# Rescheduled start of the FFN down projection (first Strassen product's loads and matmul order) and hidden-block sums moved to VectorE

A Trainium2 kernel in Tile, reviewed for correctness before it was run.

## The reference

~~~python
import math, functools
import jax, jax.numpy as jnp
from jax import lax
import numpy as np
D_MODEL = 1024
BATCH = 1
SEQ = 1024
DEPTH = 1
DEC_BATCH = 8
DEC_SEQ = 1
PAST_LEN = 8192
PAGE_SIZE = 128
N_META = 16
D_MIX = D_MODEL
HG_WIDTH = D_MIX // 2
HG_HEAD_DIM = 128
HG_HEADS = HG_WIDTH // HG_HEAD_DIM
HG_CHUNK = 64
SSM_WIDTH = D_MIX - HG_WIDTH
SSM_HEAD_DIM = 64
SSM_HEADS = SSM_WIDTH // SSM_HEAD_DIM
SSM_GROUPS = 2
SSM_STATE = 128
SSM_CHUNK = 128
CONV_WIDTH = 4
CONV_DIM = SSM_WIDTH + 2 * SSM_GROUPS * SSM_STATE
D_FF = 2816
D_IN_PROJ = 4 * HG_WIDTH + SSM_WIDTH + CONV_DIM + SSM_HEADS
SPLITS = (HG_WIDTH, 2 * HG_WIDTH, 3 * HG_WIDTH, 4 * HG_WIDTH,
          4 * HG_WIDTH + SSM_WIDTH, 4 * HG_WIDTH + SSM_WIDTH + CONV_DIM)
EPS = 1e-6
kernel_name = 'hymba_hgrn2_mamba2_macaron_step'
def rmsnorm(x, w):
    xf = x.astype(jnp.float32)
    y = xf * lax.rsqrt(jnp.mean(xf * xf, axis=-1, keepdims=True) + EPS)
    return (y * w.astype(jnp.float32)).astype(x.dtype)
def swiglu(x, wg, wu, wd):
    return (jax.nn.silu(x @ wg) * (x @ wu)) @ wd
def forget_lower_bound(lb_logits, layer):
    return jnp.cumsum(jax.nn.softmax(lb_logits.astype(jnp.float32), axis=0), axis=0)[layer]
def hgrn2_chunked(q, k, v, logf, s0, chunk):
    bsz, seqlen, nh, _ = q.shape
    dv = v.shape[-1]
    n = seqlen // chunk
    def to_chunks(t):
        return jnp.moveaxis(t.reshape((bsz, n, chunk) + t.shape[2:]), 1, 0)
    causal = jnp.tril(jnp.ones((chunk, chunk), dtype=bool))[None, :, :, None, None]
    def step(s, inp):
        qc, kc, vc, lc = inp
        b = jnp.cumsum(lc, axis=1)
        decay = jnp.exp(jnp.where(causal, b[:, :, None] - b[:, None, :], -jnp.inf))
        scores = jnp.einsum('bthk,bshk,btshk->bhts', qc, kc, decay)
        o = (jnp.einsum('bhts,bshv->bthv', scores, vc)
             + jnp.einsum('bthk,bhkv->bthv', qc * jnp.exp(b), s))
        b_last = b[:, -1]
        s = (s * jnp.exp(b_last)[..., None]
             + jnp.einsum('bshk,bshv->bhkv', kc * jnp.exp(b_last[:, None] - b), vc))
        return s, o
    s, o = lax.scan(step, s0, (to_chunks(q), to_chunks(k), to_chunks(v), to_chunks(logf)))
    return jnp.moveaxis(o, 0, 1).reshape(bsz, seqlen, nh, dv), s
def ssd_chunked(x, dt, bm, cm, h0, chunk, a_neg):
    bsz, seqlen, nh, hp = x.shape
    ng, ns = bm.shape[2], bm.shape[3]
    rep = nh // ng
    n = seqlen // chunk
    def to_chunks(t):
        return jnp.moveaxis(t.reshape((bsz, n, chunk) + t.shape[2:]), 1, 0)
    causal = jnp.tril(jnp.ones((chunk, chunk), dtype=bool))
    a_g = a_neg.reshape(ng, rep)
    def step(h, inp):
        xc, dtc, bc, cc = inp
        cum = jnp.cumsum(dtc * a_g, axis=1)
        cum_t = jnp.moveaxis(cum, 1, -1)
        seg = jnp.exp(jnp.where(causal, cum_t[..., :, None] - cum_t[..., None, :], -jnp.inf))
        cb = jnp.einsum('btgn,bsgn->bgts', cc, bc)
        y = jnp.einsum('bgts,bgrts,bsgr,bsgrp->btgrp', cb, seg, dtc, xc)
        y = y + jnp.einsum('btgn,bgrpn,btgr->btgrp', cc, h, jnp.exp(cum))
        last = cum[:, -1]
        h = (h * jnp.exp(last)[..., None, None]
             + jnp.einsum('bsgn,bsgr,bsgrp->bgrpn', bc, dtc * jnp.exp(last[:, None] - cum), xc))
        return h, y
    xg = x.reshape(bsz, seqlen, ng, rep, hp)
    dtg = dt.reshape(bsz, seqlen, ng, rep)
    h, y = lax.scan(step, h0.reshape(bsz, ng, rep, hp, ns),
                    (to_chunks(xg), to_chunks(dtg), to_chunks(bm), to_chunks(cm)))
    return jnp.moveaxis(y, 0, 1).reshape(bsz, seqlen, nh, hp), h.reshape(bsz, nh, hp, ns)
def run_segments(scan_fn, chunk, segs, state, *seqs):
    outs = []
    off = 0
    for n in segs:
        o, state = scan_fn(*[s[:, off:off + n] for s in seqs], state, math.gcd(n, chunk))
        outs.append(o)
        off += n
    return jnp.concatenate(outs, axis=1), state
def causal_conv(xbc, buf, w, b):
    xp = jnp.concatenate([buf, xbc], axis=1)
    seqlen = xbc.shape[1]
    out = b + xp[:, 0:seqlen] * w[0]
    for j in range(1, CONV_WIDTH):
        out = out + xp[:, j:j + seqlen] * w[j]
    return jax.nn.silu(out), xp[:, xp.shape[1] - (CONV_WIDTH - 1):]
def decoder_layer(h, segs, s_hg, s_ssm, s_conv, lb, n1, w1g, w1u, w1d, nm, w_in, hg_norm,
                  conv_w, conv_b, dt_bias, a_log, d_skip, ssm_norm, w_out, n2, w2g, w2u, w2d):
    f32 = jnp.float32
    bsz, seqlen, _ = h.shape
    h = h + 0.5 * swiglu(rmsnorm(h, n1), w1g, w1u, w1d)
    u = rmsnorm(h, nm) @ w_in
    q, fz, iv, g, z, xbc, dt_raw = jnp.split(u, SPLITS, axis=-1)
    fz = fz.astype(f32)
    logf = jnp.log(lb + (1.0 - lb) * jax.nn.sigmoid(fz))
    kk = (1.0 - lb) * jax.nn.sigmoid(-fz)
    hg_shape = (bsz, seqlen, HG_HEADS, HG_HEAD_DIM)
    o_hg, s_hg = run_segments(hgrn2_chunked, HG_CHUNK, segs, s_hg.astype(f32),
                              jax.nn.silu(q.astype(f32)).reshape(hg_shape), kk.reshape(hg_shape),
                              iv.astype(f32).reshape(hg_shape), logf.reshape(hg_shape))
    o_hg = o_hg * lax.rsqrt(jnp.mean(o_hg * o_hg, axis=-1, keepdims=True) + EPS)
    o_hg = o_hg.reshape(bsz, seqlen, HG_WIDTH) * hg_norm.astype(f32) * jax.nn.silu(g.astype(f32))
    xbc_act, conv_buf = causal_conv(xbc.astype(f32), s_conv.astype(f32), conv_w.astype(f32), conv_b.astype(f32))
    xs, bm, cm = jnp.split(xbc_act, (SSM_WIDTH, SSM_WIDTH + SSM_GROUPS * SSM_STATE), axis=-1)
    xs = xs.reshape(bsz, seqlen, SSM_HEADS, SSM_HEAD_DIM)
    bm = bm.reshape(bsz, seqlen, SSM_GROUPS, SSM_STATE)
    cm = cm.reshape(bsz, seqlen, SSM_GROUPS, SSM_STATE)
    dt = jax.nn.softplus(dt_raw.astype(f32) + dt_bias.astype(f32))
    a_neg = -jnp.exp(a_log.astype(f32))
    y, s_ssm = run_segments(functools.partial(ssd_chunked, a_neg=a_neg), SSM_CHUNK, segs,
                            s_ssm.astype(f32), xs, dt, bm, cm)
    y = y + d_skip.astype(f32)[:, None] * xs
    yz = (y.reshape(bsz, seqlen, SSM_WIDTH) * jax.nn.silu(z.astype(f32))).reshape(bsz, seqlen, SSM_GROUPS, -1)
    yz = yz * lax.rsqrt(jnp.mean(yz * yz, axis=-1, keepdims=True) + EPS)
    yz = yz.reshape(bsz, seqlen, SSM_WIDTH) * ssm_norm.astype(f32)
    mix = jnp.concatenate([o_hg, yz], axis=-1).astype(h.dtype) @ w_out
    h = h + mix
    h = h + 0.5 * swiglu(rmsnorm(h, n2), w2g, w2u, w2d)
    return h, s_hg, s_ssm, conv_buf
def setup_inputs(seed: int = 0) -> dict:
    key = jax.random.key(seed)
    ks = jax.random.split(key, 32)
    f32 = jnp.float32
    def nrm(k, shape, scale):
        return scale * jax.random.normal(k, shape, f32)
    L = DEPTH
    dt0 = jnp.exp(jax.random.uniform(ks[20], (L, SSM_HEADS), f32, math.log(1e-3), math.log(1e-1)))
    return {
        'x_prompt': nrm(ks[0], (BATCH, SEQ, D_MODEL), 1.0),
        'x_sample': nrm(ks[1], (DEC_BATCH, DEC_SEQ, D_MODEL), 1.0),
        'state_hgrn': nrm(ks[2], (L, DEC_BATCH, HG_HEADS, HG_HEAD_DIM, HG_HEAD_DIM), 0.3),
        'state_ssm': nrm(ks[3], (L, DEC_BATCH, SSM_HEADS, SSM_HEAD_DIM, SSM_STATE), 0.1),
        'state_conv': nrm(ks[4], (L, DEC_BATCH, CONV_WIDTH - 1, CONV_DIM), 1.0),
        'meta_tokens': nrm(ks[5], (N_META, D_MODEL), 1.0),
        'lb_logits': nrm(ks[6], (L + 1, HG_WIDTH), 0.5),
        'norm_ffn1': 1.0 + nrm(ks[7], (L, D_MODEL), 0.02),
        'w_ffn1_gate': nrm(ks[8], (L, D_MODEL, D_FF), D_MODEL ** -0.5),
        'w_ffn1_up': nrm(ks[9], (L, D_MODEL, D_FF), D_MODEL ** -0.5),
        'w_ffn1_down': nrm(ks[10], (L, D_FF, D_MODEL), D_FF ** -0.5),
        'norm_mix': 1.0 + nrm(ks[11], (L, D_MODEL), 0.02),
        'w_in': nrm(ks[12], (L, D_MODEL, D_IN_PROJ), D_MODEL ** -0.5),
        'hg_norm': 1.0 + nrm(ks[13], (L, HG_WIDTH), 0.02),
        'conv_w': nrm(ks[14], (L, CONV_WIDTH, CONV_DIM), CONV_WIDTH ** -0.5),
        'conv_b': nrm(ks[15], (L, CONV_DIM), 0.01),
        'dt_bias': dt0 + jnp.log(-jnp.expm1(-dt0)),
        'a_log': jnp.log(jax.random.uniform(ks[21], (L, SSM_HEADS), f32, 1.0, 16.0)),
        'd_skip': 1.0 + nrm(ks[16], (L, SSM_HEADS), 0.1),
        'ssm_norm': 1.0 + nrm(ks[17], (L, SSM_WIDTH), 0.02),
        'w_out': nrm(ks[18], (L, D_MIX, D_MODEL), D_MIX ** -0.5),
        'norm_ffn2': 1.0 + nrm(ks[19], (L, D_MODEL), 0.02),
        'w_ffn2_gate': nrm(ks[22], (L, D_MODEL, D_FF), D_MODEL ** -0.5),
        'w_ffn2_up': nrm(ks[23], (L, D_MODEL, D_FF), D_MODEL ** -0.5),
        'w_ffn2_down': nrm(ks[24], (L, D_FF, D_MODEL), D_FF ** -0.5),
        'norm_final': 1.0 + nrm(ks[25], (D_MODEL,), 0.02),
    }
def reference(x_prompt, x_sample, state_hgrn, state_ssm, state_conv, meta_tokens, lb_logits,
              norm_ffn1, w_ffn1_gate, w_ffn1_up, w_ffn1_down, norm_mix, w_in, hg_norm, conv_w, conv_b,
              dt_bias, a_log, d_skip, ssm_norm, w_out, norm_ffn2, w_ffn2_gate, w_ffn2_up, w_ffn2_down,
              norm_final):
    f32 = jnp.float32
    bp, seq_p, _ = x_prompt.shape
    seq_s = x_sample.shape[1]
    meta = jnp.broadcast_to(meta_tokens.astype(x_prompt.dtype)[None], (bp, N_META, D_MODEL))
    hp = jnp.concatenate([meta, x_prompt], axis=1)
    hs = x_sample
    hg_p, ssm_p, conv_p, hg_s, ssm_s, conv_s = [], [], [], [], [], []
    for l in range(DEPTH):
        lb = forget_lower_bound(lb_logits, l)
        w = (norm_ffn1[l], w_ffn1_gate[l], w_ffn1_up[l], w_ffn1_down[l], norm_mix[l], w_in[l], hg_norm[l],
             conv_w[l], conv_b[l], dt_bias[l], a_log[l], d_skip[l], ssm_norm[l], w_out[l],
             norm_ffn2[l], w_ffn2_gate[l], w_ffn2_up[l], w_ffn2_down[l])
        hp, a, b, c = decoder_layer(
            hp, (N_META, seq_p),
            jnp.zeros((bp, HG_HEADS, HG_HEAD_DIM, HG_HEAD_DIM), f32),
            jnp.zeros((bp, SSM_HEADS, SSM_HEAD_DIM, SSM_STATE), f32),
            jnp.zeros((bp, CONV_WIDTH - 1, CONV_DIM), f32),
            lb, *w)
        hg_p.append(a)
        ssm_p.append(b)
        conv_p.append(c)
        hs, a, b, c = decoder_layer(hs, (seq_s,), state_hgrn[l], state_ssm[l], state_conv[l], lb, *w)
        hg_s.append(a)
        ssm_s.append(b)
        conv_s.append(c)
    y_prompt = rmsnorm(hp[:, N_META:], norm_final)
    y_sample = rmsnorm(hs, norm_final)
    dt_out = x_prompt.dtype
    hgrn_prompt = jnp.stack(hg_p).astype(dt_out)
    ssm_prompt = jnp.stack(ssm_p).astype(dt_out)
    conv_prompt = jnp.stack(conv_p).astype(dt_out)
    hgrn_sample = jnp.stack(hg_s).astype(dt_out)
    ssm_sample = jnp.stack(ssm_s).astype(dt_out)
    conv_sample = jnp.stack(conv_s).astype(dt_out)
    return (y_prompt, y_sample, hgrn_prompt, ssm_prompt, conv_prompt, hgrn_sample, ssm_sample, conv_sample)
_drawn_inputs = setup_inputs
def setup_inputs(seed=0):
    import zlib
    import numpy as np
    out = dict(_drawn_inputs(seed))
    spreads = {}
    factors = {'norm_ffn1': 4.262,
     'hg_norm': 8.0,
     'conv_b': 4.043,
     'ssm_norm': 5.452,
     'norm_ffn2': 8.0,
     'norm_final': 2.804}
    for name, (base, spread) in spreads.items():
        noise = np.random.default_rng([zlib.crc32(name.encode()), seed]).standard_normal(out[name].shape)
        drawn = base * np.exp(spread * noise) if base else spread * noise
        out[name] = __import__('jax').numpy.asarray(drawn.astype(out[name].dtype))
    for name, factor in factors.items():
        out[name] = (out[name] * factor).astype(out[name].dtype)
    return out
~~~

## The kernel before

This version produced NaN or inf:

~~~text
NonfiniteError: hd_2_108 has 33536 nan elements, 33.33333333333333%
~~~

Parts that the change does not touch are left out, as marked.

~~~python
import math
from contextlib import ExitStack
import concourse.bass as bass
import concourse.tile as tile
from concourse import mybir
from concourse.masks import make_identity
from concourse._compat import with_exitstack
F32 = mybir.dt.float32
F32R = mybir.dt.float32r
U8 = mybir.dt.uint8
AF = mybir.ActivationFunctionType
ALU = mybir.AluOpType
PSUM = bass.MemoryType.PSUM
DRAM = bass.MemoryType.DRAM
P = 128
D = 1024
KT = D // P
NM = 16
SEQ = 1024
TP = NM + SEQ
NS = 8
T = TP + NS
DFF = 2816
EPS = 1e-6
Q = T // 4
CHUNKS = [(0, 350), (350, 350), (700, 348)]
TO = T - NM
CHUNKS_O = [(NM, 344), (NM + 344, 344), (NM + 688, 344)]
CW = 350
SW = 1056
NH = 4
SLOTS = {"u": 30, "s": 8}
NC = 9
CT = [(128 * c, 128) for c in range(8)] + [(1024, 16)]
LEVELS = [1, 2, 4, 8, 16, 32, 64]
C_Q, C_F, C_I, C_G, C_Z, C_X, C_DT = 0, 512, 1024, 1536, 2048, 2560, 3584
# ... lines 37 to 55 left out
class Core:
    def __init__(self, ctx, tc):
# ... lines 58 to 60 left out
        self.const = ent(tc.tile_pool(name="const", bufs=1))
        self.wsp = ent(tc.tile_pool(name="wsp", bufs=6))
        self.tmp = ent(tc.tile_pool(name="tmp", bufs=2))
        self.sml = ent(tc.tile_pool(name="sml", bufs=2))
        self.mis = ent(tc.tile_pool(name="mis", bufs=4, space=PSUM))
        self.dram = ent(tc.tile_pool(name="dr", bufs=1, space=DRAM))
        self.big = ent(tc.tile_pool(name="big", bufs=1))
# ... lines 68 to 74 left out
    def banks(self, n):
        self.banks_.close()
        self.acc = self.banks_.enter_context(self.tc.tile_pool(name="acc", bufs=4 // n, space=PSUM))
# ... lines 78 to 89 left out
    def slot(self, tag, w=SW, dt=F32):
        t = self.big.tile([P, SW], dt, tag=tag, name=self.uid(tag), bufs=SLOTS[tag])
        return t[:, :w]
    def t(self, w=CW):
        t = self.tmp.tile([P, 2 * Q], F32, tag="t", name=self.uid("t"), bufs=9)
        return t[:, :w]
    def raw(self, w=512):
        t = self.tmp.tile([P, 512], F32, tag="r", name=self.uid("r"), bufs=8)
        return t[:, :w]
    def psum2(self):
        assert self.pairs
        return self.acc.tile([P, 2, 512], F32, tag="acc", name=self.uid("acc"))
    def psum(self):
        assert not self.pairs
        return self.acc.tile([P, 512], F32, tag="acc", name=self.uid("acc"))
    def psm(self):
        return self.mis.tile([P, 512], F32, tag="mis", name=self.uid("mis"))
    def pack(self, tag="s"):
        return Pack(self, tag)
    def ws(self, dt=F32R):
        return self.wsp.tile([P, 1024], dt, tag="ws", name=self.uid("ws"))
# ... lines 111 to 163 left out
class Norm:
# ... lines 165 to 173 left out
    def add(self, k, q):
        K = self.K
# ... lines 176 to 183 left out
    def begin(self, q, table=True):
        K = self.K
# ... lines 186 to 195 left out
    def begin_half(self, half):
        K = self.K
# ... lines 198 to 204 left out
        def newton():
# ... lines 206 to 209 left out
            out = self.spread.tile()[:, half * 2 * self.K.Q : half * 2 * self.K.Q + 2 * self.K.Q]
            nc.vector.scalar_tensor_tensor(out, l, 3.0 * 2.0 ** (-2.0 / 3.0), r, ALU.add, ALU.mult)
        self.newton[half, half] = newton
class Spread:
# ... lines 214 to 220 left out
    def quarter(self, q):
        return self.tile()[:, q * self.K.Q : q * self.K.Q + self.K.Q]
    def lanes(self, n, cs):
        return self.tile().rearrange("p (c n t) -> p n c t", c=2, n=2)[:, n, cs]
# ... lines 225 to 237 left out
ORDER = (1, 6, 2, 5, 7, 3, 4)
# ... lines 239 to 276 left out
class Fill:
# ... lines 278 to 283 left out
    def run(self):
        K = self.K
# ... lines 286 to 310 left out
class Steps:
# ... lines 312 to 314 left out
    def before(self, i, fn):
        self.at.setdefault(max(i, 0), []).append(fn)
    def add(self, mm, post=None):
        self.steps.append((mm, post))
    def run(self):
        for i, (mm, post) in enumerate(self.steps):
# ... lines 321 to 323 left out
            if post:
                post()
        for i in sorted(self.at):
            for fn in self.at[i]:
                fn()
class Left:
# ... lines 330 to 336 left out
    def sum_(self, p, over=None):
        x, y, op = {5: (7, 4, ALU.add), 6: (5, 1, ALU.subtract), 7: (1, 7, ALU.subtract), 3: (2, 6, ALU.subtract)}[p]
        if over:
            self.raw[p] = self.raw[over]
        if p not in self.raw:
            self.raw[p] = self.K.raw(self.n * P)
        self.K.nc.vector.tensor_tensor(self.raw[p], self.raw[x], self.raw[y], op)
# ... lines 344 to 349 left out
    def split(self, p):
        self.hi(p)
        self.lo(p)
    def plan(self, S, s0, late, sums, order=ORDER, at=range(0, 14, 2), sat=None):
        his = [i - 4 + late for i in at]
        for ps, ds, fn in (
            ((1, 7, 4, 2), (-10, -10, -9, -9) if sums == 2 else (-11, -11, -10, -10), self.load),
            ((5, 6, 7, 3), sat or [d + sums for d in (-7, -7, -6, -4 if sums == 2 else -5)], self.sum_),
            (order, his, self.hi),
            (order, [d + 1 for d in his], self.lo),
        ):
            for p, d in zip(ps, ds):
                S.before(s0 + d, lambda p=p, fn=fn: fn(p))
def product(K, ps, w, op, n, first, last, more=False):
    for k in range(n):
        ks = slice(k * K.Q, k * K.Q + K.Q)
        wh, wl = (w[:, o + k * P : o + k * P + P] for o in (0, 512))
        K.mm3(ps, wh, wl, op[0][:, ks], op[1][:, ks], first and k == 0, last and k == n - 1, more)
class Unit:
    def __init__(self, K, w, ops, n, post):
        self.K, self.w, self.ops, self.n, self.post = K, w, ops, n, post
        self.ps = {}
    def bank(self, p, cs, mis):
        b = {2: 1, 3: 5, 4: 7}.get(p, p)
        if (b, cs) not in self.ps:
            K = self.K
            if len(cs) == 2:
                self.ps[b, cs] = K.psum2()[:, :, :self.K.Q]
            else:
                self.ps[b, cs] = (K.psm() if mis and b == 7 else K.psum())[:, None, :self.K.Q]
        return self.ps[b, cs]
    def step(self, S, p, c, cs, mis=False):
        def mm():
            new = p in (1, 6, 5, 7)
            b = self.bank(p, cs, mis)
            product(self.K, b[:, cs.index(c)], self.w[p], self.ops[c][p], self.n, new, True, not new)
        S.add(mm, (lambda: self.post(p, slice(cs[0], cs[-1] + 1), self.bank(p, cs, mis))) if c == cs[-1] else None)
    def both(self, S):
        for p in ORDER:
# ... lines 389 to 392 left out
class Inner:
# ... lines 394 to 399 left out
    def operands(self, tiles):
# ... lines 401 to 407 left out
        def cast(p, src):
            if p not in self.op:
                o = K.slot("s", K.T, F32R)
                self.op[p] = o[:, :n], o[:, n : 2 * n]
# ... lines 412 to 444 left out
    def product(self, p):
        K = self.K
# ... lines 447 to 452 left out
        for k in range(2):
            wh, wl = (w[:, x + k * P : x + k * P + P] for x in (o, 512 + o))
            ks = slice(k * K.Q, k * K.Q + K.Q)
            K.mm3(self.ps[b], wh, wl, hi[:, ks], lo[:, ks], new and k == 0, k == 1, not new)
    def post(self, p):
        nc = self.K.nc
        z, v, x, y = self.z, self.v, self.out(0), self.out(1)
# ... lines 460 to 476 left out
def weight_tiles(K, wg, wu, f):
    fs = slice(f * P, f * P + P)
    return Left(K, [wg[:, 0:4, fs], wu[:, 0:4, fs], wu[:, 4:8, fs], wg[:, 4:8, fs]], 4)
def pair(K, S, wg, wu, f, ops, spread, hid, late_r, first=None):
# ... lines 481 to 484 left out
    def temp(n, cs):
        n = {"g1": "x", "u0": "v"}.get(n, n) if f else n
        if n not in tm:
            tm[n] = halves(K.t(2 * K.Q))
        return tm[n][:, cs]
    def times_r(n, i, cs, src=None):
        t = temp(n, cs)
        nc.vector.tensor_mul(t, t if src is None else src, spread.lanes(i, cs))
        return t
    def post(p, cs, b):
        if p == 1:
            nc.scalar.copy(temp("z", cs), b)
        elif p == 6:
            nc.vector.tensor_add(temp("v", cs), b, temp("z", cs))
        elif p == 2 and f == 0:
            nc.scalar.copy(temp("g0", cs), b)
        elif p == 2:
# ... lines 502 to 523 left out
    def product_(n, cs):
        if "h" not in tm:
            tm["h"] = True
            hid.append(K.slot("s", K.T))
        nc.vector.tensor_mul(halves(hid[0][:, n * 2 * K.Q : n * 2 * K.Q + 2 * K.Q])[:, cs], temp(f"g{n}", cs), temp(f"u{n}", cs))
    if not first:
        if f == 1:
            left.plan(S, s0, 1, 3, ORDER, (-1, 2, 2, 6, 8, 10, 12), (-2, -1, 1, 2))
        else:
            left.plan(S, s0, 0, 0)
        Unit(K, left.w, [o.op for o in ops], 4, post).both(S)
        return
    late = {}
    def post_first(p, cs, b):
        if p == 5:
            late[cs.start] = b
        else:
            post(p, cs, b)
            if p == 6:
                post(5, cs, late[cs.start])
    order = first(S, left)
    unit = Unit(K, left.w, [o.op for o in ops], 4, post_first)
    for b in order.split():
        c = "oe".index(b[0])
        unit.step(S, int(b[1]), c, (c,), True)
    cs = slice(0, 2)
    for i, (fn, *args) in enumerate(((silu, 0, cs), (silu, 1, cs), (times_r, "u0", 0, cs), (product_, 0, cs), (times_r, "u1", 1, cs), (product_, 1, cs))):
        S.before(s0 + late_r + i + 2, lambda fn=fn, args=args: fn(*args))
STEPS2 = "a1 M15 a6 M62 a7 M73 a5 M4 a4 b1 N15 b6 N62 b7 N73 b5 N4 b4"
# ... lines 553 to 558 left out
FILL = (("M15", 30), ("M62", 33), ("M73", 36), ("M4", 39)), (("M15", 29), ("M62", 31), ("M73", 33), ("M4", 35))
TAIL = {
    38: "ga1", 40: "pa1", 41: "gb1", 43: "pb1", 45: "S3 D7", 46: "D5", 48: "S7", 49: "S5", 50: "D6", 52: "S6 D4", 54: "S4",
}, {34: "ga1", 36: "pa1 gb1", 38: "pb1", 39: "S3", 40: "D7", 41: "D5", 42: "S7", 43: "S5", 44: "D6", 46: "S6 D4", 48: "S4"}
def nested_pair(K, S, wg, wu, i, ops, spread, inners, hidden, ends):
# ... lines 564 to 567 left out
    def temp(x, n):
        n = {"g0": "z", "g1": "x", "u0": "v", "u1": "w"}.get(n, n)
        if n not in tm[x]:
            tm[x][n] = halves(K.t(2 * K.Q))
        return tm[x][n]
    def times_r(x, n, src=None):
        t = temp(x, n)
        nc.vector.tensor_mul(t, t if src is None else src, spread.lanes(int(n[1]), slice(0, 2)))
        return t
    def step(x, p, c):
        b = 5 if p == 5 else 1
        if (x, b) not in banks:
            banks[x, b] = K.psum2()[:, :, : K.Q]
        ps = banks[x, b]
        product(K, ps[:, c], lefts[x].w[p], ops[c].op[p], 4, p in (1, 5), True, p not in (1, 5))
        if not c:
            return
        if p in (1, 6, 7):
# ... lines 586 to 592 left out
    def do(name):
        c, n = name[0], name[1:]
        if c in "NM":
            inner = inners[c]
            if n == "+":
                if "tmp" not in inners:
                    inners["tmp"] = K.slot("u", K.T)
                p, t = {"N": (2, "z"), "M": (3, "x")}[c]
# ... lines 601 to 617 left out
        elif c == "p":
            if not hid[x]:
                hid[x].append(K.slot("s", K.T))
            nc.vector.tensor_mul(halves(hid[x][0][:, p * 2 * K.Q : p * 2 * K.Q + 2 * K.Q]), temp(x, f"g{p}"), temp(x, f"u{p}"))
        elif c == "s":
# ... lines 623 to 625 left out
    for plan in (PLAN2, TAIL[ends]):
        for at, names in plan.items():
            for name in names.split():
                S.before(s0 + at, lambda name=name: do(name))
    def inner_step(name):
        inner = inners[name[0]]
        for p in name[1:]:
            inner.product(int(p))
            inner.post(int(p))
    for name in STEPS2.split():
        if name[0] in "ab":
# ... lines 637 to 640 left out
        else:
            S.add(lambda: None)
    for name, at in FILL[ends]:
        S.before(s0 + at, lambda name=name: inner_step(name))
STEPS1 = [(f, q, m, b) for f, qs in ((0, (0, 1)), (1, (0, 1)), (0, (3, 2)), (1, (3, 2))) for q in qs for b in range(2) for m in "gu"]
PLAN1 = {
# ... lines 647 to 674 left out
def plain_tiles(K, S, wg, wu, x, ops, spread, columns1, columns, hid):
    nc = K.nc
    lefts = []
    for f in range(2):
        lefts.append(weight_tiles(K, wg, wu, f))
    tm = {}
    banks = {}
    def temp(f, n):
        if (f, n) not in tm:
            tm[f, n] = halves(K.t(2 * K.Q))
        return tm[f, n]
    def times_r(f, n):
        t = temp(f, n)
        nc.vector.tensor_mul(t, t, spread.lanes(int(n[1]), slice(0, 2)))
        return t
    def silu(f, n):
        t = times_r(f, f"g{n}")
        nc.scalar.activation(t, t, AF.Silu)
    def product_(f, n):
        if not hid[f]:
            hid[f].append(K.slot("s", K.T))
        nc.vector.tensor_mul(halves(hid[f][0][:, n * 2 * K.Q : n * 2 * K.Q + 2 * K.Q]), temp(f, f"g{n}"), temp(f, f"u{n}"))
    LATE = (silu, 0), (silu, 1), (times_r, "u0"), (product_, 0), (times_r, "u1"), (product_, 1)
    turned = {}
    def do(name):
# ... lines 700 to 712 left out
        elif c == "x":
            i = int(n[0])
            x.load((i, slice(int(n[1]) * 512, int(n[1]) * 512 + 512) if len(n) > 1 else slice(0, D)))
        elif c == "P":
            turned[n] = x.place(int(n[0]), int(n[1:] or 0))
# ... lines 718 to 725 left out
                fn()
            else:
                fn(int(n[1]))
        elif c == "q":
            x.square(int(n))
        elif c == "k":
            K.keep_clock(int(n))
        elif c in "ab":
            fn, *args = LATE[int(n)]
            fn("ab".index(c), *args)
        else:
            {"tbl": lambda: nc.scalar.preload_act_table_set("sqrt_and_others"), "col1": columns1, "col": columns, "dt0": lambda: x.store(0), "dt1": lambda: x.store(1), "norm": x.rms, "diag": x.diagonal, "tsilu": lambda: nc.scalar.preload_act_table_set("silu_and_others")}.get(name, lambda: x.spread_r(int(n)))()
    s0 = len(S.steps)
    for i, names in PLAN1.items():
        for name in names.split():
            if i < 0:
                do(name)
            else:
                S.before(s0 + i, lambda name=name: do(name))
    for f, q, m, b in STEPS1:
        p = {("g", 0): 1, ("u", 0): 7, ("u", 1): 4, ("g", 1): 2}[m, b]
        key = {(0, 0): 1, (0, 1): 2, (1, 0): -7, (1, 1): 3}[q % 2, b]
        def mm(f=f, q=q, m=m, b=b, p=p, key=key):
            if b == 0:
                banks[f, q, m] = K.psum()[:, : K.Q]
            if (f, q) == (0, 0):
                for k in range(4):
                    nc.tensor.matmul(banks[f, q, m], lefts[f].raw[p][:, k * P : k * P + P], ops[0].b[key][:, k * K.Q : k * K.Q + K.Q], start=b == 0 and k == 0, stop=b == 1 and k == 3)
                return
            product(K, banks[f, q, m], lefts[f].w[p], ops[q // 2].op[key], 4, b == 0, b == 1)
        def post(f=f, q=q, m=m):
            nc.scalar.copy(temp(f, f"{m}{q % 2}")[:, q // 2], banks[f, q, m])
        S.add(mm, post if b else None)
FP = DFF // P // 2
DORDER = (1, 5, 6, 7, 3, 4, 2)
GROUPS = [(0, 4), (4, 4), (8, 3)]
class Hidden:
    def __init__(self, K):
        self.K = K
        self.d = {p: K.dram.tile([P, 2, FP, self.K.Q], F32, name=K.uid("hd")) for p in ORDER}
    def block(self, hid, p):
        n = {1: 0, 12: 1, 5: 1, 2: 2, 4: 2, 3: 3, 7: 3, 6: 3}[p]
        return hid[n // 2][0][:, n % 2 * 2 * self.K.Q : n % 2 * 2 * self.K.Q + 2 * self.K.Q]
    def sum_(self, hid, p):
        t, x = (self.block(hid, n) for n in {7: (3, 12), 5: (12, 1), 6: (7, 1), 4: (2, 6)}[p])
        self.K.nc.gpsimd.dma_start(t, x, accum_op=ALU.add)
    def store(self, i, hid, p):
        self.K.nc.sync.dma_start(self.d[p][:, :, i, :], halves(self.block(hid, p)))
    def jobs(self, S, i, hid, e0, e1):
        for p, at in ((1, e0 + 2), (3, e1 + 1), (2, e1 + 2), (7, e1 + 5), (5, e1 + 6), (6, e1 + 9), (4, e1 + 11)):
            if p > 3:
                S.before(at - (2 if p == 4 or p == 6 else 3), lambda p=p: self.sum_(hid, p))
            S.before(at, lambda p=p: self.store(i, hid, p))
    def load(self, S, p, at):
        K = self.K
        op = [{}, {}]
        def load(g, c):
            i, n = GROUPS[g]
            op[c][g] = K.slot("u", n * self.K.Q, F32R), K.slot("u", n * self.K.Q, F32R)
            K.nc.sync.dma_start(op[c][g][1].bitcast(F32), self.d[p][:, c, i : i + n].rearrange("p n t -> p (n t)"))
        def hi(g, c):
            hi, lo = op[c][g]
            K.nc.scalar.copy(hi, lo.bitcast(F32))
        def lo(g, c):
            hi, lo = op[c][g]
            K.nc.vector.tensor_sub(lo, lo.bitcast(F32), hi.bitcast(F32))
        for (g, c), l, s in zip([(g, c) for g in range(3) for c in range(2)], *at):
            S.before(l, lambda g=g, c=c: load(g, c))
            S.before(s, lambda g=g, c=c: hi(g, c))
            S.before(s + 1, lambda g=g, c=c: lo(g, c))
        return op
def down(K, S, wdv, hidden, src, h, after):
    nc = K.nc
    s0 = len(S.steps)
    hs = []
    sums, w = {}, {}
    def tiles(j):
        for _ in range(2):
            h.append(K.slot("s", K.T))
            hs.append(h[-1].rearrange("p (c n t) -> p c n t", c=2, n=2))
    def residual(o, at):
        box = []
        def load():
            box.append(K.slot("u", K.T))
            nc.sync.dma_start(box[0], src(o))
        S.before(at - 8, load)
        S.before(at, lambda: nc.vector.tensor_add(h[o], h[o], box[0]))
    for o in range(KT):
        residual(o, s0 + 74 + 5 * o)
    def pieces(p, j, g, b, tag, late=0):
        i0, n = GROUPS[g]
        raw = {}
        def load(a):
            i, o = {11: (0, 0), 12: (1, 0), 21: (0, 1), 22: (1, 1)}[a]
            raw[a] = K.raw(n * P)
            nc.sync.dma_start(raw[a].rearrange("p (k c) -> p k c", k=n), wdv[:, 2 * i0 + i : 2 * (i0 + n) : 2, (2 * j + o) * P : (2 * j + o) * P + P])
        def val(x):
            return raw[x] if x in raw else sums[j, g]
        def sum_(x, y, op):
            if p == 5:
                if (j % 2, g) == (0, 0):
                    sums["slots"] = [K.slot("u", 1024) for _ in range(3)]
                sums[j, g] = sums["slots"][g][:, j % 2 * 512 : j % 2 * 512 + n * P]
            nc.vector.tensor_tensor(raw[22] if p == 7 else sums[j, g], val(x), val(y), op)
        def hi():
            src = val({1: 11, 7: 22, 4: 22, 2: 12}.get(p, 0))
            w[p, j, g] = K.ws() if tag is None else K.slot(tag, 1024, F32R)
            nc.scalar.copy(w[p, j, g][:, : n * P], src)
            box.append(src)
        def lo():
            t = w[p, j, g]
            nc.vector.tensor_sub(t[:, 512 : 512 + n * P], box[0], t[:, : n * P].bitcast(F32))
        box = []
        for a in {1: (11,), 5: (21, 22), 6: (11,), 7: (22,), 3: (12,), 4: (22,), 2: (12,)}[p]:
            S.before(b - 13, lambda a=a: load(a))
        if p in (5, 6, 7, 3):
            x, y = {5: (22, 21), 6: (0, 11), 7: (0, 22), 3: (12, 0)}[p]
            S.before(b - 9, lambda: sum_(x, y, ALU.add if p == 6 else ALU.subtract))
        S.before(b - 8 + late, hi)
        S.before(b - 7 + late, lo)
    def matmuls(p, j, g, c, op, ps):
        product(K, ps, w[p, j, g], op[c][g], GROUPS[g][1], g == 0, g == 2)
    def post(p, j, cs, b):
        if p == 1:
            tiles(j)
            for i in range(2):
                for n in range(2):
                    nc.scalar.mul(hs[2 * j + i][:, cs, n], b, -0.5 if n else 0.5)
            return
        for i, n in {5: ((0, 1), (1, 1)), 6: ((0, 1), (1, 0), (1, 1)), 7: ((1, 0), (1, 1)), 3: ((0, 1),), 4: ((1, 0),), 2: ((0, 0),)}[p]:
            t = hs[2 * j + i][:, cs, n]
            nc.vector.scalar_tensor_tensor(t, b, -0.5 if (p in (6, 3, 4)) != (n == 1) else 0.5, t, ALU.mult, ALU.add)
        for i, n in {3: ((0, 1), (1, 1)), 4: ((1, 0),), 2: ((0, 0),)}.get(p, ()):
            if then:
                for c in range(cs.start, cs.stop):
                    then(2 * j + i, 2 * c + n)
    for a, p in enumerate(DORDER):
        b = s0 + 24 * a
        if a == 0:
            at = [b + k for k in (-14, -11, -11, -9, -2, -2)], [b + k for k in (-8, -7, -6, -5, 1, 2)]
        else:
            at = [b - 22 + 3 * m for m in range(6)], [b - 16 + 3 * m for m in range(6)]
            if a == 1:
                at[0][4:], at[1][4:] = (b - 5, b - 5), (b - 2, b - 1)
        op = hidden.load(S, p, at)
        if a < 6:
            for j in range(KT // 2):
                box = []
                for g in range(3):
                    pieces(p, j, g, b + 6 * j + 2 * g, None, (4, 3, 2, 1)[3 * j + g] if a == 0 and 3 * j + g < 4 else 0)
                    for c in range(2):
                        def mm(p=p, j=j, g=g, c=c, op=op, box=box):
                            if not box:
                                box.append(K.psum2()[:, :, :K.Q])
                            matmuls(p, j, g, c, op, box[0][:, c])
                        S.add(mm, (lambda p=p, j=j, box=box: post(p, j, slice(0, 2), box[0])) if (g, c) == (2, 1) else None)
        else:
            S.before(b, lambda: K.banks(1))
            then = after(S, h, b - 48 + 24, b + 12, b + 24)
            for j in range(KT // 2):
                for g in range(3):
                    pieces(p, j, g, b + 3 * j + g, None if j < 2 else "u", (0, 0, 1, 2, 3, 4)[3 * j + g] if j < 2 else 0)
            for c in range(2):
                for j in range(KT // 2):
                    box = []
                    for g in range(3):
                        def mm(p=p, j=j, g=g, c=c, op=op, box=box):
                            if not box:
                                box.append((K.psum() if c or j else K.psm())[:, :K.Q])
                            matmuls(p, j, g, c, op, box[0])
                        S.add(mm, (lambda p=p, j=j, c=c, box=box: post(p, j, slice(c, c + 1), box[0][:, None])) if g == 2 else None)
def ffn(K, wg, wu, wd, ops, spread, src, first, after, late_r=14, plain=None):
    NF = DFF // P
    wgv = wg.rearrange("(k p) c -> p k c", p=P)
    wuv = wu.rearrange("(k p) c -> p k c", p=P)
    wdv = wd.rearrange("(f p) c -> p f c", p=P)
    E = mybir.EngineType
    with K.tc.manual_schedule(engines={E.PE, E.DVE, E.Activation, E.SP}):
        S = Steps()
        S.before(len(STEPS1) if plain else 14, lambda: K.banks(2))
        hidden = Hidden(K)
        inners = {"N": Inner(K, ops, 2), "M": Inner(K, ops, 3)}
        def operands(name, at, step, late):
            def make():
                tiles = [K.t(2 * K.Q) for n in range(3)] if name == "N" else wide()
                made, last = inners[name].operands(tiles)
                for n, fn in enumerate(made):
                    S.before(at + step * n // 2, fn)
                for n, fn in enumerate(last):
                    S.before(late + n, fn)
            S.before(at - 1, make)
        def wide():
            n, t = 2 * K.Q, K.slot("u", K.T)
            return t[:, :n], t[:, n : 2 * n], K.slot("s", K.T)[:, :n]
        for i in range(NF // 2):
            s0 = len(S.steps)
            if i >= 3:
                nested_pair(K, S, wgv, wuv, i, ops, spread, inners, hidden, i == NF // 2 - 1)
                continue
            if i == 1:
                operands("M", s0 + 18, 5, s0 + 54)
                operands("N", s0 + 40, 4, s0 + 70)
            hid = [[], []]
            if plain and i == 0:
                plain(S, wgv, wuv, hid)
                e = len(S.steps) + 20
# ... lines 932 to 934 left out
            for f in (2 * i, 2 * i + 1):
                pair(K, S, wgv, wuv, f, ops, spread, hid[f % 2], late_r, first if f == 0 else None)
                e.append(len(S.steps))
            if i == 0:
                e = late_r + 6, max(late_r + 7, e[1])
            hidden.jobs(S, i, hid, *e)
        h = []
# ... lines 942 to 944 left out
def constants(K, a):
    nc = K.nc
    cst = K.const
    K.ident = cst.tile([P, P], F32, name="ident")
    make_identity(nc, K.ident)
    K.ones = {}
    for n in (1, D):
        K.ones[n] = cst.tile([P, P], F32, name=f"ones{n}")
        nc.vector.memset(K.ones[n], 1.0 / n)
    K.eps = cst.tile([P, 1], F32, name="eps")
    nc.vector.memset(K.eps, EPS)
    K.lna = cst.tile([P, 1], F32, name="lna")
    nc.vector.memset(K.lna, -math.log(2.0) / 3.0)
def parameters(K, a):
# ... lines 959 to 964 left out
    for name, r in rows.items():
        off[name] = (n, r)
        nc.gpsimd.dma_start(prm[n - 8 : n - 8 + r, :P], a[name].rearrange("l (k p) -> (l k) p" if len(a[name].shape) == 2 else "l j (k p) -> (l j k) p", p=P))
        n += r
    first = K.const.tile([P, 8], F32, name="col1")
    K.col = K.const.tile([P, n - 8], F32, name="col")
# ... lines 971 to 978 left out
def constants_mix(K, a):
# ... lines 980 to 982 left out
    K.tri = cst.tile([P, P], F32, name="tri")
    nc.gpsimd.affine_select(K.tri, K.ones[1], pattern=[[1, P]], compare_op=ALU.is_ge, fill=0.0, base=0, channel_multiplier=-1)
    K.mid = cst.tile([P, 32], U8, name="mid")
    for r in range(0, P, 32):
        nc.gpsimd.tensor_copy(K.mid[r : r + 32], K.ident[r : r + 32, r : r + 32])
    K.mask = {}
    for m in LEVELS[:5]:
        nb = 64 // m
        f = K.sml.tile([P, 64], F32, tag="mf", name=K.uid("mf"))
        fv = f.rearrange("p (b i) -> p b i", i=m)
        on = K.ones[1][:, :64].rearrange("p (b i) -> p b i", i=m)
        nc.gpsimd.affine_select(fv, on, pattern=[[-2 * m, nb], [0, m]], compare_op=ALU.is_ge, fill=0.0, base=0, channel_multiplier=1)
        nc.gpsimd.affine_select(fv, fv, pattern=[[2 * m, nb], [0, m]], compare_op=ALU.is_ge, fill=0.0, base=m - 1, channel_multiplier=-1)
        u = cst.tile([P, 16], U8, name=f"mask{m}")
        for r in range(0, P, 32):
            nc.gpsimd.tensor_copy(u[r : r + 32], f[r : r + 32, r // 2 : r // 2 + 16])
        K.mask[m] = u
    K.four = cst.tile([P, 32], F32, name="four")
    for r in range(0, P, 32):
        nc.gpsimd.tensor_copy(K.four[r : r + 32], K.ident[r : r + 32, r : r + 32])
    l0, l1 = K.pc["lb_logits"][:, 0:4], K.pc["lb_logits"][:, 4:8]
    e = K.st0.tile([P, 12])
# ... lines 1005 to 1010 left out
    K.lb = cst.tile([P, 4], F32, name="lb")
    K.oml = cst.tile([P, 4], F32, name="oml")
    nc.vector.tensor_mul(K.lb, e[:, 0:4], e[:, 8:12])
    nc.vector.tensor_scalar(K.oml, K.lb, -1.0, 1.0, ALU.mult, ALU.add)
    K.dtb = K.st.tile([P, 8])
    nc.sync.dma_start(K.dtb, a["dt_bias"].to_broadcast([P, 8]))
    K.an = K.st.tile([P, 8])
# ... lines 1018 to 1020 left out
    K.dcol = K.st.tile([P, 4])
    for hf in range(2):
        nc.sync.dma_start(K.dcol[64 * hf : 64 * hf + 64, :], a["d_skip"].rearrange("l (j f) -> f l j", f=2)[hf].to_broadcast([64, 4]))
    K.sel16 = cst.tile([16, 8], F32, name="sel16")
    s2 = K.sml.tile([16, 8], F32, tag="s2", name="s2", bufs=1)
    nc.gpsimd.affine_select(K.sel16, K.ones[1][:16, :8], pattern=[[-1, 8]], compare_op=ALU.is_equal, fill=0.0, base=0, channel_multiplier=1)
    nc.gpsimd.affine_select(s2, K.ones[1][:16, :8], pattern=[[-1, 8]], compare_op=ALU.is_equal, fill=0.0, base=-8, channel_multiplier=1)
    nc.gpsimd.tensor_add(K.sel16, K.sel16, s2)
def token_rows(i, prompt, sample):
    if i < 8:
        return [(0, P, prompt[P * i : P * i + P, :])]
    return [(0, NS, sample)]
class Input:
    def __init__(self, K, a, wcol, ops, spread):
# ... lines 1035 to 1039 left out
        self.st = K.sml.tile([P, 3, 10], F32, tag="st0", name="st0", bufs=1)
        K.nc.vector.memset(self.st, 1.0)
        self.d = K.dram.tile([D, T], F32, name="xT")
    def load(self, *tiles):
        a = self.a
        parts = [(0, NM, a["meta_tokens"]), (NM, TP, a["x_prompt"][0]), (TP, T, a["x_sample"].rearrange("b s d -> (b s) d"))]
        for i, cs in tiles:
            t0, n = self.tiles[i]
            if i not in self.x:
                self.x[i] = self.K.slot("s" if n == P else "u", w=D)[:n]
            for p0, p1, src in parts:
                r0, r1 = max(t0, p0), min(t0 + n, p1)
                if r0 < r1:
                    self.K.nc.sync.dma_start(self.x[i][r0 - t0 : r1 - t0, cs], src[r0 - p0 : r1 - p0, cs])
    def place(self, i, b0=0):
        K = self.K
# ... lines 1056 to 1060 left out
        def parts(b):
            src = ps.rearrange("p (k t) -> p k t", t=n) if n == P else ps[:, : KT * n].rearrange("p (k t) -> p k t", t=n)[:, 4 * b : 4 * b + 4]
            for q in range(4):
                c0, c1 = max(t0, q * Q), min(t0 + n, q * Q + Q)
                if c0 < c1:
                    yield q, slice(c0 - q * Q, c1 - q * Q), src[:, :, c0 - t0 : c1 - t0]
        def scaled(b):
            for q, cs, src in parts(b):
# ... lines 1069 to 1074 left out
    def turn(self, k):
        K = self.K
# ... lines 1077 to 1087 left out
    def block(self, b, q):
        o = self.ops[q // 2]
        p = {(0, 0): 1, (0, 1): 7, (1, 0): 2, (1, 1): 3}[b, q % 2]
        if p not in o.b:
            o.new(p)
        return o.b[p].rearrange("p (k t) -> p k t", k=4)
    def raw_block(self, b, q):
        if (b, q) not in self.raw:
            self.raw[b, q] = self.K.slot("u", T).rearrange("p (k t) -> p k t", k=4)
        return self.raw[b, q]
# ... lines 1098 to 1105 left out
    def rms(self):
        K = self.K
        token_rstd(K, *(self.st[:, j] for j in range(3)))
    def diagonal(self):
        K = self.K
        self.diag = K.slot("u", T)
        for i, (t0, n) in enumerate(self.tiles):
            K.nc.scalar.activation(self.diag[:, t0 : t0 + n], K.ident[:, :n], AF.Identity, scale=self.st[:, 1, i : i + 1])
    def spread_r(self, q):
        K = self.K
# ... lines 1116 to 1130 left out
def ssm_project(K, a, o):
# ... lines 1132 to 1134 left out
    rw = K.st0.tile([P, KT, 8])
    nc.sync.dma_start(rw, wv[:, :, C_DT : C_DT + 8])
    wd = K.sml.tile([P, KT, 16], F32R, tag="wdt", name="wdt", bufs=1)
# ... lines 1138 to 1140 left out
    def proj_dt(c):
        c0, w = CHUNKS[c]
        ps = K.psum()
        for k in range(KT):
            nc.tensor.matmul(ps[:16, :w], wd[:, k], K.xhi[k][:, c0 : c0 + w], start=k == 0, stop=False)
            nc.tensor.matmul(ps[:16, :w], wd[:, k], K.xlo[k][:, c0 : c0 + w], start=False, stop=k == KT - 1)
        nc.scalar.copy(dtT[:, c0 : c0 + w], ps[:16, :w])
    sc = K.slot("u", w=D)[:24]
# ... lines 1149 to 1152 left out
    sb = K.st0.tile([P, 8, 8, 3])
# ... lines 1154 to 1156 left out
    def unit(k):
        rt = K.slot("u", w=T + 3)
        nc.gpsimd.memset(rt[:, 0:3], 0.0)
        left = [3]
        def ev(c0, w, ps):
# ... lines 1162 to 1166 left out
    def conv(k, rt):
# ... lines 1168 to 1177 left out
        nc.scalar.activation(act, act, AF.Silu)
        K.xs.append(act)
    def conv_rows():
        pr = K.psm()
# ... lines 1182 to 1194 left out
def ssm_decay(K, dtT):
    nc = K.nc
    ps = K.psm()
    for c, (t0, n) in enumerate(CT):
        nc.tensor.matmul(ps[:n, 8 * c : 8 * c + 8], dtT[:, t0 : t0 + n], K.sel16, start=True, stop=True)
    nc.tensor.matmul(ps[:8, 72:80], dtT[:, TP:T], K.sel16, start=True, stop=True)
    def small(name):
        return (K.st if name in ("dt", "dta", "cum", "wdec", "ecl") else K.st0).tile([P, 80])
    K.dt = small("dt")
    x = small("dtx")
    nc.gpsimd.memset(x, 0.0)
    bc = K.dtb[:, None, :].broadcast_to([P, 8, 8])
    nc.vector.tensor_add(x[:, 0:64].rearrange("p (c h) -> p c h", h=8), ps[:, 0:64].rearrange("p (c h) -> p c h", h=8), bc)
# ... lines 1208 to 1232 left out
    K.cum = small("cum")
    nc.gpsimd.memset(K.cum[:, 64:80], 0.0)
    nc.vector.tensor_copy(K.cum[:, 0:64], pc_[:, 0:64])
    nc.vector.tensor_copy(K.cum[:16, 64:72], pc_[:16, 64:72])
# ... lines 1237 to 1247 left out
    ct = K.st0.tile([72, P])
    nc.vector.tensor_copy(ct, pt[:72, :P])
    K.cumd = K.dram.tile([72, P], F32, name="cumd")
    nc.sync.dma_start(K.cumd, ct)
def ssm_scan(K, a, o, fill, conv_rows):
    nc = K.nc
    hts = K.pack()
    hbuf = [hts.tile([P, 512]) for _ in range(2)]
    xs, B, C = K.xs[0:4], K.xs[4:6], K.xs[6:8]
    state = {}
    def front(c):
        t0, n = CT[c]
        r8 = slice(8 * c, 8 * c + 8)
        mt = K.slot("s", w=1024).rearrange("p (h t) -> p h t", h=8)
        nc.sync.dma_start(mt[:, :, :n], K.cumd[r8, :n].partition_broadcast(P))
        tk = K.pack()
        ec, bt, cbm = tk.tile([P, 4, P]), tk.tile([P, 256]), tk.tile([P, 2, P])
        cs = slice(t0, t0 + n)
        if c > 0:
            for f in range(2):
# ... lines 1268 to 1292 left out
    def back(c, hT):
        t0, n = CT[c]
        r8 = slice(8 * c, 8 * c + 8)
        cs = slice(t0, t0 + n)
        mt, ec, bt, xdt, xw = state.pop(c)
        ps = K.psm()
# ... lines 1299 to 1338 left out
def ssm_samples(K, a, o, fill):
# ... lines 1340 to 1342 left out
    expd = ex.tile([8, 4, P])
    o8 = ex.tile([8, 512])
# ... lines 1345 to 1350 left out
    dT = st.tile([8, 16])
# ... lines 1352 to 1357 left out
    dec = st.tile([P, 4, 8])
    dx = st.tile([P, 4, 8])
    ys = st.tile([P, 4, 8])
# ... lines 1361 to 1366 left out
    br = st.tile([8, 512])
    nc.scalar.copy(br, pr[:8])
    bd = K.dram.tile([8, 512], F32, name="sbd")
# ... lines 1370 to 1418 left out
def norm_rows(K, v, r, inv, fill):
# ... lines 1420 to 1439 left out
    d = K.dram.tile([1, SW], F32, name=K.uid("nr"))
    nc.sync.dma_start(d[:, :1024].rearrange("o (b i) -> (o b) i", i=32), a[:32, 0, :32])
    nc.sync.dma_start(d[:, 1024:TO], a[:1, 0, 32 : 32 + NS])
    nc.sync.dma_start(r[:, :TO], d[:, :TO].to_broadcast([P, TO]))
def late_norms(K, pieces, gate, fill):
    nc = K.nc
    ys = [K.y[2 + i][:, NM:] for i in range(2)]
# ... lines 1447 to 1518 left out
def hgrn_scan(K, a, o, hd, u, fill):
# ... lines 1520 to 1523 left out
    def small(tag, r, w=P):
        return K.sml.tile([r, w], F32, tag=tag, name=K.uid(tag), bufs=1)
# ... lines 1526 to 1539 left out
    vd = K.dram.tile([8, P], F32, name=K.uid("vd"))
# ... lines 1541 to 1594 left out
    for li, m in enumerate(LEVELS):
# ... lines 1596 to 1643 left out
        fn = fp.tile([P, n])
# ... lines 1645 to 1707 left out
    return pieces
def hgrn_out(K, hd, pieces, g, tag, fill):
    nc = K.nc
    vw, rw = K.slot(tag), K.slot(tag)
# ... lines 1712 to 1746 left out
class Final:
# ... lines 1748 to 1750 left out
    def begin(self):
        K, n = self.K, self.n
        self.st = K.sml.tile([P, 4], F32, tag="ssq", name=K.uid("ssq"))
# ... lines 1754 to 1772 left out
class LastFinal:
# ... lines 1774 to 1790 left out
    def first(self):
        K = self.K
        self.begin()
        self.st = K.sml.tile([P, 6, 3], F32, tag="ssl", name="ssl", bufs=1)
# ... lines 1795 to 1841 left out
def body(ctx, tc, a, o):
    nc = tc.nc
    K = Core(ctx, tc)
# ... lines 1845 to 1847 left out
    hsp = K.dram.tile([D, T], F32, name="hspill")
# ... lines 1849 to 1890 left out
    md = K.dram.tile([2 * P, TO], F32, name="mspill")
# ... lines 1892 to 1968 left out
    hd2 = [K.dram.tile([P, TO], F32, name=K.uid("hd")) for k in range(KT)]
# ... lines 1970 to 2053 left out
_INS = [
# ... lines 2055 to 2058 left out
_OUTS = [
# ... lines 2060 to 2068 left out
def kernel(**inputs):
# ... lines 2070 to 2075 left out
    for name in _INS:
        x = _np.ascontiguousarray(inputs[name])
        arrays[f"in_{name}_dram"] = x
        a[name] = nc.dram_tensor(f"in_{name}_dram", x.shape, mybir.dt.from_np(x.dtype), kind="ExternalInput").ap()
    for i, (name, shape) in enumerate(_OUTS):
        o[name] = nc.dram_tensor(f"out_{i}_dram", shape, F32, kind="ExternalOutput").ap()
# ... lines 2082 to 2086 left out
~~~

## The change

The down projection begins while the last gate/up pair is still finishing. The loads of the last hidden group for the first product are placed later, and that product's weight pieces are issued in an order that reaches the group only after two output pairs have worked through the groups already available. The in-place sums of hidden blocks, formerly accumulating DMAs from GpSimd, become VectorE adds in the same schedule. This keeps TensorE fed across the boundary without reading a hidden block before its store.

~~~diff
--- before.py
+++ after.py
@@ -767,9 +767,9 @@
         n = {1: 0, 12: 1, 5: 1, 2: 2, 4: 2, 3: 3, 7: 3, 6: 3}[p]
         return hid[n // 2][0][:, n % 2 * 2 * self.K.Q : n % 2 * 2 * self.K.Q + 2 * self.K.Q]
     def sum_(self, hid, p):
         t, x = (self.block(hid, n) for n in {7: (3, 12), 5: (12, 1), 6: (7, 1), 4: (2, 6)}[p])
-        self.K.nc.gpsimd.dma_start(t, x, accum_op=ALU.add)
+        self.K.nc.vector.tensor_add(t, t, x)
     def store(self, i, hid, p):
         self.K.nc.sync.dma_start(self.d[p][:, :, i, :], halves(self.block(hid, p)))
     def jobs(self, S, i, hid, e0, e1):
         for p, at in ((1, e0 + 2), (3, e1 + 1), (2, e1 + 2), (7, e1 + 5), (5, e1 + 6), (6, e1 + 9), (4, e1 + 11)):
@@ -861,25 +861,28 @@
                     then(2 * j + i, 2 * c + n)
     for a, p in enumerate(DORDER):
         b = s0 + 24 * a
         if a == 0:
-            at = [b + k for k in (-14, -11, -11, -9, -2, -2)], [b + k for k in (-8, -7, -6, -5, 1, 2)]
+            at = [b + k for k in (-14, -11, -11, -9, 2, 2)], [b + k for k in (-8, -7, -6, -5, 5, 6)]
         else:
             at = [b - 22 + 3 * m for m in range(6)], [b - 16 + 3 * m for m in range(6)]
             if a == 1:
                 at[0][4:], at[1][4:] = (b - 5, b - 5), (b - 2, b - 1)
         op = hidden.load(S, p, at)
         if a < 6:
-            for j in range(KT // 2):
-                box = []
-                for g in range(3):
-                    pieces(p, j, g, b + 6 * j + 2 * g, None, (4, 3, 2, 1)[3 * j + g] if a == 0 and 3 * j + g < 4 else 0)
-                    for c in range(2):
-                        def mm(p=p, j=j, g=g, c=c, op=op, box=box):
-                            if not box:
-                                box.append(K.psum2()[:, :, :K.Q])
-                            matmuls(p, j, g, c, op, box[0][:, c])
-                        S.add(mm, (lambda p=p, j=j, box=box: post(p, j, slice(0, 2), box[0])) if (g, c) == (2, 1) else None)
+            order = [(j, g) for j in range(KT // 2) for g in range(3)]
+            if a == 0:
+                order[2:6] = (1, 0), (1, 1), (0, 2), (1, 2)
+            boxes = {}
+            for m, (j, g) in enumerate(order):
+                box = boxes.setdefault(j, [])
+                pieces(p, j, g, b + 2 * m, None, max(4 - m, 0) if a == 0 else 0)
+                for c in range(2):
+                    def mm(p=p, j=j, g=g, c=c, op=op, box=box):
+                        if not box:
+                            box.append(K.psum2()[:, :, :K.Q])
+                        matmuls(p, j, g, c, op, box[0][:, c])
+                    S.add(mm, (lambda p=p, j=j, box=box: post(p, j, slice(0, 2), box[0])) if (g, c) == (2, 1) else None)
         else:
             S.before(b, lambda: K.banks(1))
             then = after(S, h, b - 48 + 24, b + 12, b + 24)
             for j in range(KT // 2):
~~~

## The check

The check is the build for the chip, then a run in the instruction-level simulator with its race detector on. The run must end, and the outputs must be finite and agree with the reference within bounds. The ways it can end:

A. it passes
B. a data race: two accesses to the same memory (SBUF, PSUM or DRAM) that nothing orders, a PSUM bank conflict among them
C. a semaphore race: a wait that different increments can meet, or an increment or clear that is not ordered with a wait and can change what the wait sees
D. deadlock or hang: instructions wait on each other for ever, whether the build finds the cycle, the simulator stops, or the run times out
E. NaN or inf turns up in an output or on the way
F. wrong values: finite, but they differ from the reference by more than the check allows
G. a read of memory that was never written or still holds another tile's data, or an access out of bounds
H. the build refuses the kernel: no space, an operand or instruction that the hardware rules do not allow, or a check of the builder such as low-precision accumulation
I. the chip stops the program with an error

## The review, before the run

**What failed before.** The NaN count 33536 is 128 × 262, one third of a [128, 3·262] read. `GROUPS[2] = (8, 3)` is the only three-slab group, so one slab, i = 10, was unwritten. For p = 1 that group was loaded at b−2.

**Is the store now first?** This is the place that deserves least trust, because `PLAN2` is not shown.
- If each `a`/`b` entry of `STEPS2` adds two steps and each inner entry one, a nested pair has 28 steps. `FILL` agrees: 30, 33, 36 and 39 are the next pair's M placeholders at 2, 5, 8 and 11.
- Down's b is therefore pair step 28. The old load sat at 26 and the new one at 30.
- N73 falls at 22 and N4 at 25.
- If S1 sits at 30 it still runs first, since the pair registers its `before` calls earlier than `down` does. Only S1 at 31 or later would repeat the NaN.

**Other products.** From `TAIL[1]`, S3, S7, S5, S6 and S4 land at b+11, +14, +15, +18 and +20. The p = 5 load of group 2 is at +19. The p = 6 loads of group 2 are at +38 and +41. All later products load after their stores. Tile orders each DRAM load after the store written earlier in code.

**Operands in time.** Group 2 hi runs before steps 5 and 6, lo before steps 6 and 7. `order` becomes (0,0), (0,1), (1,0), (1,1), (0,2), (1,2), and so on. Group 2 is first multiplied at m = 4, which is steps 8 and 9. Safe.

**Order is complete.** The slice `order[2:6]` permutes the same four entries. Each m still adds two steps, so `b + 2 * m` matches. `max(4 - m, 0)` reproduces the old late values 4, 3, 2, 1.

**PSUM.** Boxes j = 0 and j = 1 are open together, and `banks(2)` gives two two-bank slots. j = 0 closes after step 9, j = 1 after step 11, and j = 2 opens at step 12. Each (j, c) group has its own bank, so `first` at g = 0 cannot clear another group's bits; the Trainium skill's PSUM page puts that zero region within one bank. The shown nested products leave the inner ones to `mis`; the inner allocation itself is hidden.

**Slots.**
- `u`: the p = 1 group 2 tiles start later and end at the same step, so their live range shrinks.
- `s`: h0 and h1 are taken after step 9 instead of 5, and the last two after step 23, past S4 at +20.
- `ws` and `r`: timing per m is unchanged.

**VectorE sums.** `tensor_add(t, t, x)` computes the same t += x on equal [128, 2 * K.Q] fp32 slices.
- D7 reads block 12 before D5 overwrites it. D6 reads block 1 unchanged, and D4 reads the finished 6.
- - S3 precedes D7 and S7 precedes D6, both in `jobs` and in the visible `TAIL` order, and S2 precedes D4 in `jobs`. Tile makes each add wait for the store's read.
- VectorE now waits on SP stores, which adds edges. They point forward in code order. An SP load blocked on a slot released later could close a cycle, but the `raw` releases in `Left.plan` and `pieces` come before the loads that reuse them.

**Closures and side state.** `box`, `j`, `g` and `c` are bound as defaults. `tiles(j)` runs for j = 0 then 1, so `h` stays in index order. `sums["slots"]` is created only for p = 5, which keeps the natural order.

**Numerics.** Only accumulation interleaving across banks changes; each bank still sees g = 0, 1, 2. What remains open is code beyond the old stopping point and the elided inner products.

Chances: A 0.68, B 0.04, C 0.01, D 0.07, E 0.08, F 0.06, G 0.02, H 0.03, I 0.01.

Forecast: A

## The result

The version gave wrong values.

~~~text
output 0 (1, 1024, 1024): relative error 9.860e-01 (under 2e-2 is asked for); farthest at (0, 78, 693): 8.946465492248535 for -11.585116386413574
output 1 (8, 1, 1024): relative error 2.486e-06 (under 2e-2 is asked for); farthest at (0, 0, 207): -1.4650076627731323 for -1.465036392211914
output 2 (1, 1, 4, 128, 128): relative error 1.758e-06 (under 2e-2 is asked for); farthest at (0, 0, 3, 61, 46): -0.5262404084205627 for -0.5262462496757507
output 3 (1, 1, 8, 64, 128): relative error 3.513e-06 (under 2e-2 is asked for); farthest at (0, 0, 7, 42, 13): 2.4464194774627686 for 2.4464097023010254
output 4 (1, 1, 3, 1024): relative error 1.214e-06 (under 2e-2 is asked for); farthest at (0, 0, 0, 727): -2.1029746532440186 for -2.102968215942383
output 5 (1, 8, 4, 128, 128): relative error 1.335e-06 (under 2e-2 is asked for); farthest at (0, 0, 2, 98, 56): 0.7657861709594727 for 0.76579350233078
output 6 (1, 8, 8, 64, 128): relative error 2.189e-06 (under 2e-2 is asked for); farthest at (0, 7, 7, 36, 101): 2.9905495643615723 for 2.9905412197113037
output 7 (1, 8, 3, 1024): relative error 7.083e-07 (under 2e-2 is asked for); farthest at (0, 6, 2, 513): -1.9063211679458618 for -1.9063256978988647
~~~

## The repair

A later version passed the same check. Against the failing version:

~~~diff
--- before.py
+++ after.py
@@ -848,19 +848,19 @@
     def post(p, j, cs, b):
         if p == 1:
             tiles(j)
             for i in range(2):
                 for n in range(2):
                     nc.scalar.mul(hs[2 * j + i][:, cs, n], b, -0.5 if n else 0.5)
             return
         for i, n in {5: ((0, 1), (1, 1)), 6: ((0, 1), (1, 0), (1, 1)), 7: ((1, 0), (1, 1)), 3: ((0, 1),), 4: ((1, 0),), 2: ((0, 0),)}[p]:
             t = hs[2 * j + i][:, cs, n]
-            nc.vector.scalar_tensor_tensor(t, b, -0.5 if (p in (6, 3, 4)) != (n == 1) else 0.5, t, ALU.mult, ALU.add)
+            nc.vector.scalar_tensor_tensor(t, b, -0.5 if (p in (6, 3)) != (n == 1) else 0.5, t, ALU.mult, ALU.add)
         for i, n in {3: ((0, 1), (1, 1)), 4: ((1, 0),), 2: ((0, 0),)}.get(p, ()):
             if then:
                 for c in range(cs.start, cs.stop):
                     then(2 * j + i, 2 * c + n)
     for a, p in enumerate(DORDER):
         b = s0 + 24 * a
         if a == 0:
             at = [b + k for k in (-14, -11, -11, -9, 2, 2)], [b + k for k in (-8, -7, -6, -5, 5, 6)]
         else:
~~~

## Why

The fault is one sign in `post` of `down`, a line the change did not touch:

`nc.vector.scalar_tensor_tensor(t, b, -0.5 if (p in (6, 3, 4)) != (n == 1) else 0.5, t, ALU.mult, ALU.add)`

The down projection is a seven-product Strassen-type scheme. Let A be the weight blocks (first index output-tile parity, second f parity) and X the hidden blocks (first index f parity, second token half n). The operands follow from `pieces`, `block` and `sum_`:

- M1 = A11·X11 and M2 = A12·X21.
- M5 = (A22−A21)(X11+X12).
- M6 = (A11+A22−A21)(X11+X12+X22).
- M7 = (A11−A21)(X12+X22).
- M3 = (A12−A22+A21−A11)·X22.
- M4 = A22(X11+X12+X21+X22).

Output block (i=1, n=0) must be 0.5(A21·X11 + A22·X21). The correct combination is M1 − M6 + M7 + M4:

- X11: A11 − (A11+A22−A21) + A22 = A21.
- X12 and X22: −(A11+A22−A21) + (A11−A21) + A22 = 0.
- X21: A22.

For p = 4 the only target is `4: ((1, 0),)`. There `(p in (6, 3, 4))` is True and `(n == 1)` is False, so the factor is −0.5. The block becomes 0.5·C21 − M4, which is finite and wrong. The other three blocks come out right: (0,0) = M1+M2, (0,1) = −M1−M5+M6+M3, (1,1) = −M1−M5+M6−M7.

The report fits. Its farthest element is (0, 78, 693). Prompt token 78 is in quarter 0, and quarters 0 and 2 have n = 0. Feature 693 is in output tile 5, which is odd, so i = 1. That is the faulty block. The samples are in quarter 3 with n = 1, and output 1 agrees to 2.486e-06. The final RMS norm also spoils the even tiles of each affected token.

The repair replaces `(6, 3, 4)` by `(6, 3)`. M4 now enters with +0.5 and the identity holds. That is the whole diff, and the later version passed, so it is a cure. The moved loads, the reordered steps and the `tensor_add` remain in the passing version. They have nothing to do with this failure, and the earlier NaN did not return.

The wrong sign was already in the version before. That run stopped at the NaN in `hd_2_108`, so its values were never compared.

What the evidence does not settle: the calls of `ffn` are left out. If the first FFN also runs this `down`, its error should pass into the mixer. Outputs 2 and 3 are right nevertheless. The 254 prompt tokens in quarter 3 may let the states forget it, but no run shows that.

## On a chip

Yes: the chip would execute the same multiply by −0.5 and add, and so give wrong finite values; nothing in that arithmetic raises an error. This rests on the arithmetic in the code; no run on a chip is shown.

## The review in hindsight

The review of the numerics stopped at "Only accumulation interleaving across banks changes; each bank still sees g = 0, 1, 2." That is true of the change, but stopping there took the arithmetic of the unchanged lines as proven. The version before had ended in a NaN, so nothing shown had ever compared the down projection with the reference.

The review did note "What remains open is code beyond the old stopping point", yet it left that open and gave F 0.06. All the lines needed were printed: `block`, `sum_`, the operand tables in `pieces`, and `post`. Multiplying out block (1, 0) would have given X21 the coefficient −A22 where +A22 is needed.

The statement "`tensor_add(t, t, x)` computes the same t += x" is true. It compared the new sum with the old one, and the sum is right; the sign that `post` gives M4 was not checked.

The scheduling work held up. The order, slots and banks it passed are unchanged in the version that passed the check.

## What to carry to other kernels

When the version before a change stopped on an earlier failure, its later arithmetic may have no passing run behind it, so check unchanged lines as if they were new. For a Strassen-type product, expand each output block from the operand sums and the signs, and require every unwanted coefficient to cancel and each wanted one to come out with its right sign. After a wrong-value report, map the farthest element to its tile parity and token block: here that pointed at the one block whose sign was wrong.
